# A change to a kernel

A Trainium2 kernel in Tile for eight cores. Each change is traced through the code before it is run; then its result is given, and at the end why.

## The inputs

From the reference program:

~~~python
D_MODEL = 1024
BATCH = 1
SEQ = 1024
DEPTH = 2
DEC_BATCH = 1
DEC_SEQ = 256
PAST_LEN = 128
N_MIXERS = 2
N_ATTN_LAYERS = (DEPTH + 1) // 2
N_SSM_LAYERS = DEPTH // 2
GROUP_PATTERNS = ((128, 1), (512, 4), (2048, 16))
N_ATT_GROUPS = len(GROUP_PATTERNS)
HEADS_PER_GROUP = 16
HEAD_DIM = 64
ATT_WIDTH = HEADS_PER_GROUP * HEAD_DIM
ATT_IN_COLS = N_ATT_GROUPS * 3 * ATT_WIDTH + ATT_WIDTH
ROPE_THETA = 10000.0
SSM_WIDTH = D_MODEL
SSM_GROUP = 16
SSM_GROUPS = SSM_WIDTH // SSM_GROUP
SSM_STATE = 64
SSM_CHUNK = 128
DT_MIN = 0.001
DT_MAX = 0.1
NORM_EPS = 1e-6
kernel_name = "hybrid_dilated_attn_s5_encoder"
~~~

The reference program's inputs, by name, type and shape, before any split over the cores:

~~~text
x_prompt: bfloat16 [1, 1024, 1024]
x_sample: bfloat16 [1, 256, 1024]
attn_norm: bfloat16 [1, 1024]
attn_w_in: bfloat16 [1, 1024, 10240]
attn_w_out: bfloat16 [1, 1024, 1024]
ssm_norm: bfloat16 [1, 1024]
ssm_w_in: bfloat16 [1, 1024, 2048]
ssm_a_re: bfloat16 [1, 2, 64, 64]
ssm_a_im: bfloat16 [1, 2, 64, 64]
ssm_log_step: bfloat16 [1, 2, 64]
ssm_b_re: bfloat16 [1, 2, 64, 64, 16]
ssm_b_im: bfloat16 [1, 2, 64, 64, 16]
ssm_c_re: bfloat16 [1, 2, 64, 16, 64]
ssm_c_im: bfloat16 [1, 2, 64, 16, 64]
ssm_d: bfloat16 [1, 1024]
ssm_w_glu: bfloat16 [1, 1024, 1024]
ssm_b_glu: bfloat16 [1, 1024]
ssm_w_out: bfloat16 [1, 1024, 1024]
final_norm: bfloat16 [1024]
~~~

## The kernel

This version passes the check below. Parts that the changes do not touch are left out, as marked.

~~~python
import math
import numpy as np
import concourse.bass as bass
import concourse.tile as tile
from concourse.libnrt import PhysicalAddress, get_dma_mask_from_physical
from concourse.replica_groups import logical_to_physical_core_id
from concourse import mybir
F32 = mybir.dt.float32
BF = mybir.dt.bfloat16
H = mybir.dt.float16
AF = mybir.ActivationFunctionType
ALU = mybir.AluOpType
X = mybir.AxisListType.X
D = 1024
KC = 8
TP, TS = 1024, 256
T = TP + TS
NEG = -1.0e30
ALL8 = ("core_a", "core_b", "hbm")
GROUPS = [list(range(8))]
ET = mybir.EngineType
EPS = 1e-6
def input_shard_spec():
    g = (None, None, ALL8)
    return {
        "x_prompt": (None, ALL8, None),
        "x_sample": (None, ALL8, None),
        "ssm_a_re": g + (None,),
        "ssm_a_im": g + (None,),
        "ssm_log_step": g,
        "ssm_b_re": g + (None, None),
        "ssm_b_im": g + (None, None),
        "ssm_c_re": g + (None, None),
        "ssm_c_im": g + (None, None),
        "ssm_d": (None, ALL8),
    }
class Seg:
    def __init__(self, seq, g):
        self.seq, self.g = seq, g
        self.off = 0 if seq == 0 else TP
        self.S = TP if seq == 0 else TS
        self.dil = (1, 4, 16)[g]
        self.L = self.S // self.dil
        self.banded = self.L >= 128
        if self.banded:
            self.nt = self.L // 128
            self.cols = [(c, t) for c in range(self.dil) for t in range(self.nt)]
            self.vt = []
            for c in range(self.dil):
                b = [0] + list(range(64, self.L, 128)) + [self.L]
                self.vt += [(c, b[i], b[i + 1]) for i in range(len(b) - 1)]
            self.w = min(256, self.L)
            if self.nt == 2:
                self.w = 192
        else:
            self.cols = list(range(self.S // 128))
            self.vt = [(j, 0, 128) for j in self.cols]
            self.w = 128
        self.ncol = len(self.cols)
    def toks(self, ap, c, lo, hi):
        if self.banded:
            return ap[:, self.dil * lo + c:self.dil * (hi - 1) + c + 1:self.dil]
        st = self.ncol
        return ap[:, st * lo + c:st * (hi - 1) + c + 1:st]
    def q(self, ap, col):
        if self.banded:
            c, t = self.cols[col]
            return self.toks(ap, c, 128 * t, 128 * t + 128)
        return self.toks(ap, col, 0, 128)
    def win(self, col):
        if self.banded:
            c, t = self.cols[col]
            lo, hi = max(0, 128 * t - 64), min(self.L, 128 * t + 192)
            return lo, hi, lo - (128 * t - 64)
        return 0, 128, 256 if self.L == 64 else 384
    def k(self, ap, col):
        lo, hi, _ = self.win(col)
        return self.toks(ap, self.cols[col][0] if self.banded else col, lo, hi)
    def blocks(self, col):
        if not self.banded:
            return [(0, 128, col)]
        c, t = self.cols[col]
        lo, hi, _ = self.win(col)
        mid = 128 * t + 64
        base = c * (self.nt + 1)
        return [(0, mid - lo, base + t), (mid - lo, hi - mid, base + t + 1)]
SEGS = {(s, g): Seg(s, g) for s in range(2) for g in range(3)}
def consts():
    c = {}
    inv = 10000.0 ** (-np.arange(0, 64, 2, dtype=np.float64) / 64)
    inv = inv.astype(np.float32)
    ang = np.arange(TP, dtype=np.float32)[:, None] * inv[None, :]
    cs = np.tile(np.concatenate([np.cos(ang).T[:, :512], np.sin(ang).T[:, :512], np.cos(ang).T[:, 512:], np.sin(ang).T[:, 512:]], 1), (4, 1))
    c["cs"] = cs
    p = np.arange(128)[:, None]
    k = np.arange(256)[None, :] - p
    band = np.where((k >= 0) & (k <= 128), 0.0, NEG)
    q = np.arange(128)
    b64 = np.where(q[:, None] % 2 == q[None] % 2, 0.0, NEG)
    b16 = np.where(q[:, None] % 8 == q[None] % 8, 0.0, NEG)
    c["mask"] = np.concatenate([band, b64, b16], 1)
    gf = [np.arange(n)[None, :] // d == p for n, d in ((512, 4), (1024, 8), (256, 2))]
    c["gf"] = np.concatenate(gf, 1)
    ms = [p % d == np.arange(d)[None] for d in (4, 8, 2)]
    c["ms"] = np.concatenate(ms, 1)
    E = np.zeros((128, 8, 240))
    for g in range(8):
        for cc in range(16):
            E[16 * g + cc, g, 112 + cc] = 1
    c["E"] = E.reshape(128, -1)
    nv = np.zeros((2, 17))
    nv[0, :8] = np.arange(7, -1, -1)
    nv[1, :8] = np.arange(8)
    nv[0, 8:] = np.arange(9)
    nv[1, 8:] = np.arange(8, -1, -1)
    kv = np.concatenate([np.arange(128), np.arange(32)])
    sg = np.ones((128, 1))
    sg[:64, 0] = -1
    c["f32s"] = np.concatenate([np.tile(nv.reshape(1, -1), (128, 1)), np.tile(kv[None], (128, 1)), sg,
                                np.full((128, 1), np.pi / 2), np.full((128, 1), EPS)], 1)
    c["bo"] = p % 32 == q[None] % 32
    c["id"] = np.eye(128)
    c["d16"] = np.arange(16)[:, None] == np.arange(128)[None] % 16
    return c
DBG = None
def kernel(tc, ins, outs):
    import ml_dtypes
    nc = tc.nc
    V, A, G, PE, SP = nc.vector, nc.scalar, nc.gpsimd, nc.tensor, nc.sync
    C = consts()
    I32 = mybir.dt.int32
    def dbg(name, t, shape, dt):
        if DBG is not None:
            d = nc.dram_tensor("dbg_" + name, list(shape), dt)
            SP.dma_start(out=d[:], in_=t)
    def load_const(pool, name, dt, q=SP):
        a = C[name].astype({BF: ml_dtypes.bfloat16, H: np.float16, F32: np.float32}[dt])
        t = pool.tile(list(a.shape), dt, name="k_" + name)
        q.dma_start(out=t[:], in_=nc.inline_tensor(a, name="c_" + name)[:, :])
        return t
    def rsqrt(pool, y, x, shape, nm):
        t = pool.tile(shape, F32, name="rt" + nm)[:]
        A.activation(out=y, in_=x, func=AF.Abs_reciprocal_sqrt, scale=1.0 / D, bias=epst)
        V.tensor_scalar(out=x, in0=x, scalar1=1.0 / D, scalar2=EPS, op0=ALU.mult, op1=ALU.add)
        V.tensor_tensor(out=t, in0=y, in1=y, op=ALU.mult)
        V.scalar_tensor_tensor(out=t, in0=t, scalar=-0.5, in1=x, op0=ALU.mult, op1=ALU.mult)
        V.scalar_tensor_tensor(out=y, in0=t, scalar=1.5, in1=y, op0=ALU.add, op1=ALU.mult)
    def tt(e, out, in0, in1, op=ALU.mult):
        e.tensor_tensor(out=out, in0=in0, in1=in1, op=op)
    MAGIC = 12582912.0
    DG = 16
    pid = SP.partition_id()
    from contextlib import ExitStack
    with ExitStack() as es:
        K = es.enter_context(tc.sbuf_pool(name="keep", bufs=1))
        B = es.enter_context(tc.sbuf_pool(name="big", bufs=1))
        xo = K.tile([128, D], BF, name="xo")
        xos = K.tile([32, D], BF, name="xos")
        idb = K.tile([128, 128], BF, name="idb")
        idh = K.tile([128, 128], H, name="idh")
        gTb = K.tile([128, 3, KC], BF, name="gTb")
        gT = K.tile([128, 3, KC], F32, name="gT")
        g1, g2 = gT[:, 0], gT[:, 1]
        fs = K.tile([128, 197], F32, name="fs")
        nvv = fs[:, 0:34].rearrange("p (d n) -> p d n", d=2)
        kv, sgn, hpi, epst = fs[:, 34:194], fs[:, 194:195], fs[:, 195:196], fs[:, 196:197]
        yT = K.tile([128, 8, 160], BF, name="yT")
        yAll = K.tile([128, 8, 160], BF, name="yAll")
        bg = K.tile([128, KC], F32, name="bg")
        zer = K.tile([128, 512], H, name="zer")
        ones = K.tile([128, 128], BF, name="ones")
        def load_vec(i, nm):
            with nc.allow_non_contiguous_dma(reason="small"):
                SP.dma_start(out=gTb[:, i], in_=ins[nm][0, :].rearrange("(k p) -> p k", p=128))
        def cdram(name, dt):
            a = C[name].astype({BF: ml_dtypes.bfloat16, H: np.float16, F32: np.float32}[dt])
            return nc.inline_tensor(a, name="c_" + name)[:, :]
        Wb = K.tile([128, DG, 128], BF, name="Wb")
        Wb2 = K.tile([128, DG, 128], BF, name="Wb2")
        Wc = K.tile([128, DG, 9, 16], BF, name="Wc")
        Wc2 = K.tile([128, DG, 9, 16], BF, name="Wc2")
        M0 = K.tile([128, 8, 128], BF, name="M0")
        ck = K.tile([128, DG, 160], BF, name="ck")
        sk = K.tile([128, DG, 160], BF, name="sk")
        rho = K.tile([128, DG], F32, name="rho")
        xTp = B.tile([128, KC, TP], H, name="xTp", tag="a")
        xTs = B.tile([128, KC, TS], H, name="xTs", tag="a2")
        QK = B.tile([128, 8, T], H, name="QK", tag="b")
        Wall = B.tile([128, KC, 10, 128], BF, name="Wall", tag="c")
        PO = {}
        off = 0
        for key, S_ in SEGS.items():
            PO[key] = (off, S_.ncol, S_.w)
            off += 2 * S_.ncol * S_.w
        Pall = B.tile([128, off], H, name="Pall", tag="p")
        R = B.tile([128, 8192], H, name="R", tag="r")
        def P(s, g):
            o, n, w = PO[s, g]
            return Pall[:, o:o + 2 * n * w].rearrange("p (h n w) -> p h n w", h=2, n=n)
        wsrc = ins["attn_w_in"][0].rearrange("(k p) n -> p k n", p=128)
        QG = {("q", 0): 0, ("q", 1): 1, ("k", 0): 2, ("k", 1): 3, ("q", 2): 4, ("k", 2): 5,
              ("v", 0): 6, ("v", 1): 7, ("v", 2): 8, "z": 9}
        def load_slots(lo, hi):
            for key, i in QG.items():
                if lo <= i < hi:
                    base = 9 * D if key == "z" else (3 * key[1] + "qkv".index(key[0])) * D
                    SP.dma_start(out=Wall[:, :, i, :], in_=wsrc[:, :, bass.ds(pid * 128 + base, 128)])
        def a2a(dst, src):
            with tc.collective(replica_groups=GROUPS, shared_outs=[dst[:]], sems=1) as cc:
                inc = cc.remote_dma_broadcast_einops(dst[:], src[:], remote_sem=cc.sems[0], rearrange="R p S c -> S p R c")
                cc.wait_inc(cc.sems[0], inc, acquire=[dst[:]])
        def load_wt(name, lo, hi, tag):
            t = B.tile([128, KC, hi - lo], BF, name=f"w_{name}{lo}", tag=tag)
            SP.dma_start(out=t[:], in_=ins[name][0].rearrange("(k p) n -> p k n", p=128)[:, :, lo:hi])
            return t
        LW = {}
        def tail_loads():
            LW["wz"] = load_wt("ssm_w_in", D, 2 * D, "b")
            LW["wo"] = load_wt("attn_w_out", 0, D, "a")
            LW["wi"] = load_wt("ssm_w_in", 0, D, "c")
            Ec = LW["Ec"] = B.tile([128, 1920], BF, name="Ec", tag="a2")
            SP.dma_start(out=Ec[:], in_=cdram("E", BF))
        def exchange_y():
            a2a(yAll, yT)
            LW["w2"] = load_wt("ssm_w_out", 0, D, "r")
            wg = LW["wg"] = B.tile([128, KC, D], BF, name="wg", tag="p")
            G.tensor_copy(out=wg[:, 0, 0:1], in_=yAll[:, 0, 0:1])
            SP.dma_start(out=wg[:], in_=ins["ssm_w_glu"][0].rearrange("(k p) n -> p k n", p=128))
        PS = es.enter_context(tc.psum_pool(name="ps1", bufs=1))
        def mm_tile(nm="mm", dt=F32, n=512):
            return PS.tile([128, n], dt, name=nm, tag="mm", bufs=3)
        def st_tile(nm, shape, dt):
            return PS.tile(shape, dt, name=nm, tag="st", bufs=1)
        with tc.sbuf_pool(name="mid", bufs=1) as CT, tc.sbuf_pool(name="att", bufs=1) as AT:
            araw = CT.tile([16, 4, 64], BF, name="araw")
            lsb = CT.tile([128, DG], BF, name="lsb")
            xm = CT.tile([128, KC, 160], H, name="xm", tag="xm")
            Bs = CT.tile([128, 2, DG, 16], BF, name="Bs")
            dT16 = CT.tile([16, 8], BF, name="dT16")
            d16 = CT.tile([16, 128], F32, name="d16")
            cr = CT.tile([128, 2, 3, 64], BF, name="craw")
            mask = AT.tile([128, 512], BF, name="mask")
            gf = AT.tile([128, 1792], BF, name="gf")
            ms = AT.tile([128, 14], F32, name="ms")
            def pall(o, n, dt):
                w = n * (2 if dt in (F32, I32) else 1)
                v = Pall[:, o:o + w]
                return v if dt == H else v.bitcast(dt)
            wvs = []
            def repack(slots, act=False):
                wv = AT.tile([128, KC, 2, 128], BF, name="wv", bufs=2)
                for gg_ in range(2):
                    for hh_ in range(2):
                        c0 = 64 * gg_ + 32 * hh_
                        (A.copy if act else V.tensor_copy)(
                            out=wv[:, :, :, c0:c0 + 32],
                            in_=Wall[:, :, slots[gg_], 64 * hh_:64 * hh_ + 64].rearrange("p k (f c) -> p k f c", f=2))
                wvs.append(wv)
# ... lines 259 to 270 left out
            ss = CT.tile([128, 2], F32, name="ss")
            rr = CT.tile([128, 2], F32, name="rr")
# ... lines 273 to 277 left out
            for _ in range(14):
                PE.matmul(wm[:], zer[:, 0:128], zer[:], start=True, stop=True)
            A.activation(out=junk, in_=xo[:], func=AF.Square, accum_out=ss[:, 0:1])
            V.tensor_tensor_reduce(out=xss, in0=xos[:], in1=xos[:], scale=1.0, scalar=0.0, op0=ALU.mult, op1=ALU.add,
                                   accum_out=ss[0:32, 1:2])
            V.tensor_copy(out=idh[:], in_=idb[:])
            V.tensor_copy(out=gT[:, 0], in_=gTb[:, 0])
            rsqrt(CT, rr[:], ss[:], [128, 2], "a")
# ... lines 286 to 288 left out
            for kk in range(2):
                ps = mm_tile("tr", H, 640)
                for i in range(4):
                    k = 4 * kk + i
                    PE.transpose(ps[:, 160 * i:160 * i + 128], xs[:, 128 * k:128 * k + 128], idh[:])
                    PE.transpose(ps[:, 160 * i + 128:160 * i + 160], xss[:, 128 * k:128 * k + 128], idh[0:32, 0:32])
                for i in range(4):
                    k = 4 * kk + i
                    if kk:
                        A.activation(out=xm[:, k, :], in_=ps[:, 160 * i:160 * i + 160], func=AF.Copy, scale=g1[:, k:k + 1])
                    else:
                        V.tensor_scalar(out=xm[:, k, :], in0=ps[:, 160 * i:160 * i + 160], scalar1=g1[:, k:k + 1], scalar2=None, op0=ALU.mult)
            with tc.collective(replica_groups=GROUPS, shared_outs=[xTp[:], xTs[:]], sems=3) as cc:
                xp4 = xTp[:].rearrange("p k (r t) -> p k r t", t=128)
                xs4 = xTs[:].rearrange("p k (r t) -> p k r t", t=32)
                incs = []
                for i, (dst, src) in enumerate(((xp4[:, 0:4], xm[:, 0:4, 0:128]), (xp4[:, 4:8], xm[:, 4:8, 0:128]), (xs4, xm[:, :, 128:160]))):
                    incs.append(cc.remote_dma_broadcast_einops(dst, src, remote_sem=cc.sems[i], repeat="R p k t -> S p k R t"))
                for i, dst in enumerate((xp4[:, 0:4], xp4[:, 4:8], xs4)):
                    cc.wait_inc(cc.sems[i], incs[i], acquire=[dst])
            G.memset(R[:, 0:1], 0.0)
            G.memset(mask[:, 0:1], 0.0)
# ... lines 311 to 317 left out
            with nc.allow_non_contiguous_dma(reason="small"):
                for i, (a_, b_) in enumerate((("ssm_b_re", "ssm_b_im"), ("ssm_b_im", "ssm_b_re"))):
                    for hh, nm in enumerate((a_, b_)):
                        SP.dma_start(out=Bs[64 * hh:64 * hh + 64, i], in_=ins[nm][0].rearrange("d g p c -> p (d g) c"))
                SP.dma_start(out=dT16[:], in_=ins["ssm_d"][0].rearrange("(g c) -> c g", c=16))
            for d in range(2):
                for i, nm in enumerate(("ssm_c_re", "ssm_c_im", "ssm_c_re")):
                    SP.dma_start(out=cr[:, d, i, :], in_=ins[nm][0, d].rearrange("g c p -> (g c) p"))
            SP.dma_start(out=d16[:], in_=cdram("d16", F32))
# ... lines 327 to 334 left out
            are = CT.tile([128, DG], F32, name="are")
            aim = CT.tile([128, DG], F32, name="aim")
# ... lines 337 to 340 left out
            dt_ = CT.tile([128, DG], F32, name="dt")
            A.activation(out=dt_[:], in_=lsb[:], func=AF.Exp)
            ldr = CT.tile([128, DG], F32, name="ldr")
            tt(V, ldr[:], are[:], dt_[:])
            ldi = CT.tile([128, DG], F32, name="ldi")
            tt(V, ldi[:], aim[:], dt_[:])
            def frac(dst, src, shape, nm, t=None, e=V):
                if t is None:
                    t = CT.tile(shape, F32, name="fr" + nm)[:]
                e.tensor_scalar(out=t, in0=src, scalar1=MAGIC, scalar2=-MAGIC, op0=ALU.add, op1=ALU.add)
                tt(e, dst, src, t, ALU.subtract)
            turns = CT.tile([128, DG], F32, name="turns")
            V.tensor_scalar(out=turns[:], in0=ldi[:], scalar1=1.0 / (2 * math.pi), scalar2=None, op0=ALU.mult)
            frac(turns[:], turns[:], [128, DG], "a")
            turn8 = CT.tile([128, DG], F32, name="turn8")
            V.tensor_scalar(out=turn8[:], in0=turns[:], scalar1=8.0, scalar2=None, op0=ALU.mult)
            frac(turn8[:], turn8[:], [128, DG], "b")
            TW = 6.283185
            def trig(dst_c, dst_s, arg, shape, nm, t, e=V):
                frac(arg, arg, shape, nm, t, e)
                A.activation(out=dst_s, in_=arg, func=AF.Sin, scale=TW)
                A.activation(out=arg, in_=arg, func=AF.Abs)
                A.activation(out=dst_c, in_=arg, func=AF.Sin, scale=-TW, bias=hpi)
            pw_m = CT.tile([128, DG, 17], F32, name="pw_m", tag="u2")
            pw_a = CT.tile([128, DG, 17], F32, name="pw_a", tag="u1")
# ... lines 366 to 371 left out
            pr = CT.tile([128, DG, 17], F32, name="pr")
            pi = CT.tile([128, DG, 17], F32, name="pi")
            trig(pr[:], pi[:], pw_a[:], [128, DG, 17], "p", pall(0, 272, F32).rearrange("p (g k) -> p g k", k=17))
            t1 = CT.tile([128, DG], F32, name="t1")
            t2 = CT.tile([128, DG], F32, name="t2")
            den = CT.tile([128, DG], F32, name="den")
# ... lines 378 to 387 left out
            def chirp(d):
                karg, t, d8 = kargs[d]
                V.tensor_scalar(out=t, in0=karg, scalar1=MAGIC, scalar2=-MAGIC, op0=ALU.add, op1=ALU.add)
                tt(G, karg, karg, t, ALU.subtract)
                A.activation(out=sk[:, d8], in_=karg, func=AF.Sin, scale=TW)
                A.activation(out=karg, in_=karg, func=AF.Abs)
                A.activation(out=ck[:, d8], in_=karg, func=AF.Sin, scale=-TW, bias=hpi)
            chirp(0)
            repack((2, 3), True)
            BLK = ((0, 512), (512, 512), (1024, 256))
            last = {"n": 0}
            def xk(k, o, n):
                return xTp[:, k, o:o + n] if o < TP else xTs[:, k, o - TP:o - TP + n]
# ... lines 401 to 416 left out
            def proj(pt, wv, f, o, n, ks):
                for k in ks:
                    PE.matmul(pt[:, 0:n], wv[:, k, f, :], xk(k, o, n), start=(k == 0), stop=(k == KC - 1))
            def proj_rope(wv, outs_):
                for o, n in BLK:
                    for f in range(2):
                        pt = mm_tile()
                        for k in range(KC):
                            PE.matmul(pt[:, 0:n], wv[:, k, f, :], xk(k, o, n), start=(k == 0), stop=(k == KC - 1))
                            if k < KC - 1:
                                yield n
                        rope(f, pt, o, n, outs_)
                        yield n
            nat = AT.tile([128, 3, 10, 2, 2], F32, name="nat")
            stA = AT.tile([128, 80], F32, name="stA")
            stB = AT.tile([128, 3, 80], BF, name="stB")
            stD = AT.tile([128, 2, 80], F32, name="stD")
            SO = {(0, 1): (0, 32, 8), (0, 2): (32, 64, 8), (1, 1): (64, 72, 2), (1, 2): (72, 80, 2)}
            def stv(t, s, g):
                a, b, n = SO[s, g]
                return t[..., a:b].rearrange("p (q h c) -> p q h c", h=2, c=n)
            def stat(s, g, col, q, h):
                if g == 0:
                    return nat[:, 0, 8 * s + col, q, h:h + 1]
                return stv(stA[:], s, g)[:, q, h, col:col + 1]
            scb = [PS.tile([128, 2, 256], F32, name="sc", tag="sc", bufs=4) for _ in range(4)]
            def quad(tiles):
                todo = []
                last["q"] = last.get("q", 1) ^ 1
                for f in range(2):
                    for i, (s, g, h, col) in enumerate(tiles):
                        S_ = SEGS[s, g]
# ... lines 449 to 464 left out
            VT = {}
            def values(g):
                for s in range(2):
                    S_ = SEGS[s, g]
                    nv = len(S_.vt)
                    vt = AT.tile([128, nv, 128], H, name=f"V{s}{g}")
# ... lines 471 to 491 left out
            sz = AT.tile([128, T], H, name="sz")
            def gate():
                for o, n in BLK:
                    ps = mm_tile()
                    for k in range(KC):
                        PE.matmul(ps[:, 0:n], Wall[:, k, 9, :], xk(k, o, n), start=(k == 0), stop=(k == KC - 1))
                        yield n
                    A.activation(out=sz[:, o:o + n], in_=ps[:, 0:n], func=AF.Tanh, scale=0.5)
                    V.scalar_tensor_tensor(out=sz[:, o:o + n], in0=sz[:, o:o + n], scalar=1.0, in1=ps[:, 0:n], op0=ALU.add, op1=ALU.mult)
            def advance(gen, cols):
                n = 0
                while n < cols:
                    c = next(gen, None)
                    if c is None:
                        return
                    n += c
            ALL = 10 ** 9
# ... lines 509 to 526 left out
            nr = CT.tile([128, DG], F32, name="nr")
            ni = CT.tile([128, DG], F32, name="ni")
# ... lines 529 to 531 left out
            fr = CT.tile([128, DG], F32, name="fr")
            fi = CT.tile([128, DG], F32, name="fi")
# ... lines 534 to 543 left out
            dbg("QA0", QK[:, 0], [128, T], H)
            repack((4, 5), True)
            from itertools import chain
            sh = [128, DG, 16]
            def bc(t):
                return t[:].unsqueeze(2).to_broadcast(sh)
            Bb1 = CT.tile(sh, F32, name="Bb1")
            Bb2 = CT.tile(sh, F32, name="Bb2")
            u1 = CT.tile(sh, F32, name="u1", tag="u1")
            u2 = CT.tile(sh, F32, name="u2", tag="u2")
# ... lines 554 to 559 left out
            Bbb = CT.tile(sh, BF, name="Bbb")
            G.tensor_copy(out=Bbb[:], in_=Bb1[:])
            Cs = CT.tile([128, 2, DG, 16], F32, name="Cs")
            pre = []
            for d in range(2):
                for i in range(2):
                    def ctr(d=d, i=i):
                        ps = st_tile("pc", [128, 128], BF)
                        PE.transpose(ps[:], cr[:, d, i:i + 2, :].rearrange("p a b -> p (a b)"), idb[:])
                        A.activation(func=AF.Copy, out=Cs[:, i, 8 * d:8 * d + 8, :], in_=ps[:].rearrange("p (g c) -> p g c", c=16))
                    pre.append(ctr)
            midt = []
            ropeB = proj_rope(wvs[2], [(4, 0, 64), (6, 64, 128)])
            work = chain(values(0), values(1), gate(), values(2))
            def power_tables():
                y2_ = CT.tile([128, DG, 8], F32, name="y2_")
                G.tensor_scalar(out=y2_[:], in0=pi[:, :, 0:8], scalar1=sgn, scalar2=None, op0=ALU.mult)
                x1_ = CT.tile([128, DG, 9], F32, name="x1_")
                G.tensor_scalar(out=x1_[:], in0=pr[:, :, 8:17], scalar1=sgn, scalar2=-1.0, op0=ALU.mult, op1=ALU.mult)
                s4, s5 = [128, 4, 8, 16], [128, 4, 9, 16]
                for q in range(4):
                    d4 = slice(4 * q, 4 * q + 4)
                    wt = CT.tile(s5, F32, name="wt", tag="wt")[:, :, 0:8]
                    wu = CT.tile(s5, F32, name="wu", tag="wu")[:, :, 0:8]
                    wtb = CT.tile([128, 4, 128], BF, name=f"wtb{q}")
# ... lines 585 to 587 left out
                    def tr(d4=d4, wtb=wtb):
                        ps = st_tile("pw", [128, 512], BF)
                        for i in range(4):
                            PE.transpose(ps[:, 128 * i:128 * i + 128], wtb[:, i, :], idb[:])
                        pv4 = ps[:].rearrange("p (g x) -> p g x", x=128)
                        A.activation(func=AF.Copy, out=Wb[:, d4, :], in_=pv4)
                        G.tensor_copy(out=Wb2[:, d4, 0:64], in_=Wb[:, d4, 64:128])
                        G.tensor_scalar(out=Wb2[:, d4, 64:128], in0=Wb[:, d4, 0:64], scalar1=-1.0, scalar2=None, op0=ALU.mult)
                    midt.append(tr)
                    vt_ = CT.tile(s5, F32, name="vt_", tag="wt")
                    vu = CT.tile(s5, F32, name="vu", tag="wu")
# ... lines 599 to 612 left out
            dTf = CT.tile([16, 8], F32, name="dTf")
            V.tensor_copy(out=dTf[:], in_=dT16[:])
            Kc = CT.tile([16, 8, 240], BF, name="Kc", tag="xm")
            k0 = CT.tile([16, 8, 16], F32, name="k0")
            for q in range(2):
                for d in range(2):
                  def kcs(q=q, d=d):
                    ps = st_tile("pk", [16, 512], F32)
                    for i in range(4):
                        dg = 8 * d + 4 * q + i
                        PE.matmul(ps[:, 128 * i:128 * i + 128], Bbb[:, dg, :],
                                  Wc[:, dg, d:d + 8, :].rearrange("p a b -> p (a b)"), start=True, stop=True)
                    pv4 = ps[:].rearrange("p (g x) -> p g x", x=128)
                    g4 = slice(4 * q, 4 * q + 4)
                    if d == 0:
                        A.activation(func=AF.Copy, out=Kc[:, g4, 128:240], in_=pv4[:, :, 16:128])
                        tt(V, k0[:, g4], d16[:, 0:16].unsqueeze(1).to_broadcast([16, 4, 16]), dTf[:, g4].unsqueeze(2).to_broadcast([16, 4, 16]))
                        tt(V, k0[:, g4], k0[:, g4], pv4[:, :, 0:16], ALU.add)
                    else:
                        A.activation(func=AF.Copy, out=Kc[:, g4, 0:112], in_=pv4[:, :, 0:112])
                        tt(V, Kc[:, g4, 112:128], k0[:, g4], pv4[:, :, 112:128], ALU.add)
                  midt.append(kcs)
# ... lines 635 to 645 left out
            GF = {(0, 1): (0, 4, 0), (0, 2): (512, 8, 4), (1, 1): (1536, 2, 12), (1, 2): (1536, 2, 12)}
            F = R[:, 0:3840].rearrange("p (g t) -> p g t", g=3)
            def weights():
# ... lines 649 to 653 left out
                for s in range(2):
                    nT = 8 if s == 0 else 2
                    for g in (1, 2):
                        o, nd, mo = GF[s, g]
                        ps = st_tile("fw", [128, nT, 4, nd], F32)
                        a0, b0, n0 = SO[s, g]
                        for t in range(nT):
                            oo = o + 128 * (t % 4 if (s, g) == (0, 1) else t)
                            for r in range(3):
                                rhs = stB[:, r, a0:b0].rearrange("p (q c) -> p q c", c=n0)
                                if (s, g) == (0, 1):
                                    rhs = rhs[:, :, t // 4::2]
                                PE.matmul(ps[:, t], gf[:, oo:oo + 128], rhs, start=(r == 0), stop=(r == 2))
                        tmp = AT.tile([128, 32, 8], F32, name="fwt", bufs=2)[:, 0:4 * nT, 0:nd]
# ... lines 668 to 670 left out
                bmin = AT.tile([128, 10, 2], F32, name="bmin")
                tt(V, bmin[:], nat[:, 0, :, 0, :], nat[:, 1, :, 0, :], ALU.min)
                tt(V, bmin[:], bmin[:], nat[:, 2, :, 0, :], ALU.min)
                ef = AT.tile([128, 3, 10, 2], F32, name="ef")
# ... lines 675 to 678 left out
                dd = AT.tile([128, 3, 10, 2], F32, name="dd")
                tt(V, dd[:], ef[:], nat[:, :, :, 1, :])
                den = AT.tile([128, 10, 2], F32, name="den_")
# ... lines 682 to 684 left out
                fh = AT.tile([128, 3, 10, 2], H, name="fh")
# ... lines 686 to 689 left out
                fl += [[(g, t) for g in range(3)] for t in (8, 9)]
                for k, lst in enumerate(fl):
                    ps = OB["F"][:] if k % 2 else st_tile("F", [128, 512], F32)[:]
                    for n, (g, t) in enumerate(lst):
                        for h in range(2):
                            PE.matmul(ps[64 * h:64 * h + 64, 128 * n:128 * n + 128], fh[:, g, t, h:h + 1].to_broadcast([128, 64]), idh[:],
                                      start=True, stop=True, skip_group_check=True, tile_position=(0, 64 * h))
                    g, t = lst[0]
                    if k < 6:
                        dst, src = F[:, g, 128 * t:128 * t + 512], ps
                    else:
                        dst, src = F[:, :, 128 * t:128 * t + 128], ps[:, 0:384].rearrange("p (g t) -> p g t", g=3)
                    if k % 2:
                        V.tensor_copy(out=dst, in_=src)
                    else:
                        A.activation(out=dst, in_=src, func=AF.Copy)
                    for g, t in lst:
                        if g == 2:
                            tt(G, F[:, 2, 128 * t:128 * t + 128], F[:, 2, 128 * t:128 * t + 128], sz[:, 128 * t:128 * t + 128])
                    yield
            tmc = [R[:, 3840 + 512 * j:4352 + 512 * j] for j in range(4)]
            acc = R[:, 5888:7168]
            def combine(g, b_, o_, n):
                c0 = 512 * b_
                a_, t_ = acc[:, c0:c0 + n], tmc[last["c"] % 4][:, 0:n]
                if g == 0:
                    tt(V, a_, o_, F[:, 0, c0:c0 + n])
                    return
                last["c"] += 1
                tt(V, t_, o_, F[:, g, c0:c0 + n])
                if g == 1:
                    tt(V, a_, a_, t_, ALU.add)
                    tt(V, a_, a_, sz[:, c0:c0 + n])
                else:
                    y_ = yT[:, :, 128:160] if b_ == 2 else yT[:, 4 * b_:4 * b_ + 4, 0:128]
                    r_ = 8 if b_ == 2 else 4
                    tt(V, y_, a_.rearrange("p (r t) -> p r t", r=r_), t_.rearrange("p (r t) -> p r t", r=r_), ALU.add)
            last["c"] = 0
            def zero_bank(b_):
                PE.matmul(b_, zer[:, 0:128], zer[:], start=True, stop=False, skip_group_check=True)
            OB = {}
            def banks(s, g):
                if (s, g) == (1, 1):
                    return [OB[1, 0][0][:, 256:512]]
                if s == 1 and g == 0:
                    l = OB[1, 0] = [OB["F"]]
                elif s == 1:
                    l = [scb[2][:].rearrange("p a b -> p (a b)")]
                elif g == 1:
                    l = [scb[2][:].rearrange("p a b -> p (a b)"), scb[3][:].rearrange("p a b -> p (a b)")]
                else:
                    l = [mm_tile("o"), mm_tile("o")]
                for t in l:
                    zero_bank(t[:, 0:512])
                if (s, g) == (0, 0):
                    OB["F"] = mm_tile("o")
                return [t[:, 0:256] if s else t[:, 0:512] for t in l]
            batches = []
            for s, g in ((0, 0), (0, 1), (1, 0), (1, 1), (1, 2), (0, 2)):
                    S_ = SEGS[s, g]
                    blks = [(col,) + b for col in range(S_.ncol) for b in S_.blocks(col)]
                    for m in (128, 64):
                        lst = [b for b in blks if b[2] == m]
                        batches += [(s, g, m, lst[b0:b0 + 4]) for b0 in range(0, len(lst), 4)]
            def flip(i):
                s, g, m, part = batches[i]
                ps = scb[i % 2][:].rearrange("p a b -> p (a b)").bitcast(H).rearrange("p (a h q) -> p a h q", a=4, h=2)
                for jj, (col, co, w, vi) in enumerate(part):
                    for h in range(2):
                        PE.transpose(ps[0:m, jj, h, :], P(s, g)[:, h, col, co:co + w], idh[:])
                PT = AT.tile([128, 4, 2, 128], H, name="PT", bufs=3)
                n_ = len(part)
                if i % 2 or i < 4:
                    A.activation(out=PT[0:m, 0:n_], in_=ps[0:m, 0:n_], func=AF.Copy)
                else:
                    V.tensor_copy(out=PT[0:m, 0:n_], in_=ps[0:m, 0:n_])
                return PT
            def attend(i, PT, only=None):
                s, g, m, part = batches[i]
                S_ = SEGS[s, g]
                for jj, (col, co, w, vi) in enumerate(part):
                    if s == 1:
                        pieces = [(ob[0], lambda a: S_.q(a, col), 0, 128)]
                    elif g == 0:
                        pieces = [(ob[col // 4], lambda a: a[:, 128 * (col % 4):128 * (col % 4) + 128], 0, 128)]
                    elif g == 1:
                        c, t = S_.cols[col]
                        pieces = [(ob[t], lambda a: a[:, c::4], 0, 128)]
                    else:
                        pieces = [(ob[b_], lambda a: a[:, col::8], 64 * b_, 64) for b_ in range(2)]
                    for (bank, vw, q0, qn) in pieces if only is None else pieces[only:only + 1]:
                        for h in range(2):
                            dst = bank[64 * h:64 * h + 64, :]
                            PE.matmul(vw(dst), VT[s, g][0:m, vi, 64 * h:64 * h + 64], PT[0:m, jj, h, q0:q0 + qn],
                                      start=False, stop=False, skip_group_check=True, tile_position=(0, 64 * h))
                if only is None and (i + 1 == len(batches) or batches[i + 1][0:2] != (s, g)):
                    for b_, o_ in enumerate(ob):
                        todo.append((g, 2 if s else b_, o_, 256 if s else 512))
            wgen = weights()
            next(wgen)
            todo = []
            ready = False
            prev = None
            cur = None
            ob = None
            for i in range(len(batches)):
                PT = flip(i)
                for _ in range(1 if i < 2 else 2):
                    ready = next(wgen, True) or ready
                while ready and todo:
                    combine(*todo.pop(0))
                if prev is not None:
                    if batches[i - 1][0:2] != cur:
                        cur = batches[i - 1][0:2]
                        ob = banks(*cur)
                    attend(i - 1, prev)
                prev, prev2 = PT, prev
                if i == len(batches) - 2:
                    held = PT
                    cur = batches[i][0:2]
                    PTn = flip(i + 1)
                    ob = banks(*cur)
# ... lines 812 to 828 left out
        with tc.sbuf_pool(name="ph2", bufs=1) as P2, \
# ... lines 830 to 835 left out
            def pt():
                last["b"] += 1
                return ring[(last["b"] - 1) % len(ring)]
            def v3(ps, n):
                return ps[:, 0:160 * n].rearrange("p (a t) -> p a t", t=160)
            def clear(ps, n=512):
                PE.matmul(ps[:, 0:n], zer[:, 0:128], zer[:, 0:n], start=True, stop=False, skip_group_check=True)
            def hold(ps, n):
                for _ in range(n):
                    PE.matmul(ps[:], zer[:, 0:128], zer[:], start=True, stop=True, skip_group_check=True)
            warm = P2.tile([128, 2], F32, name="warm")
            A.activation(out=warm[:, 0:1], in_=ones[:, 0:1], func=AF.Abs_reciprocal_sqrt)
            x1h = P2.tile([128, 8, 128], BF, name="x1h")
            x1l = P2.tile([128, 8, 128], BF, name="x1l")
            x1s = P2.tile([128, 8, 32], F32, name="x1s")
            xg = P2.tile([128, 8, 160], BF, name="xg")
            sq = P2.tile([128, 8, 160], BF, name="sq")
            xb = [pt() for _ in range(3)]
            for ps, (a, b) in zip(xb, N3):
                clear(ps)
                for n in range(a, b):
                    c0 = 160 * (n - a)
                    PE.matmul(ps[:, c0:c0 + 128], xo[:, 128 * n:128 * n + 128], idb[:], start=False, stop=False, skip_group_check=True)
                    PE.matmul(ps[:, c0 + 128:c0 + 160], xos[:, 128 * n:128 * n + 128], idb[0:32, 0:32], start=False, stop=False, skip_group_check=True)
            pss = pt()
            hold(pss, 4)
            for ps, (a, b) in zip(xb, N3):
                for n in range(a, b):
                    c0 = 160 * (n - a)
                    for k in range(KC):
                        PE.matmul(ps[:, c0:c0 + 160], wo[:, k, 128 * n:128 * n + 128], yAll[:, k, :], start=False, stop=(k == KC - 1), skip_group_check=True)
                pv = v3(ps, b - a)
                tt(V, xg[:, a:b], pv, g2[:, a:b].unsqueeze(2).to_broadcast([128, b - a, 160]))
                A.activation(out=sq[:, a:b], in_=pv, func=AF.Square)
            uS = P2.tile([128, 8, 160], BF, name="uS")
            uA = P2.tile([128, 8, 160], BF, name="uA")
            sz2 = P2.tile([128, 8, 160], BF, name="sz2")
            rB = P2.tile([128, 160], F32, name="rB")
            sB = P2.tile([128, 160], F32, name="sB")
            rb_t = P2.tile([128, 160], F32, name="rb_t")
            def project(w_, a, b):
                ps = pt()
                for n in range(a, b):
                    c0 = 160 * (n - a)
                    for k in range(KC):
                        PE.matmul(ps[:, c0:c0 + 160], w_[:, k, 128 * n:128 * n + 128], xg[:, k, :], start=(k == 0), stop=(k == KC - 1))
                return ps
            def rb3(a, b):
                return rB[:].unsqueeze(1).to_broadcast([128, b - a, 160])
# ... lines 885 to 887 left out
            for ka, kb in N3:
                for p_, (a, b) in zip(ub, N3):
                    for n in range(a, b):
                        c0 = 160 * (n - a)
                        for k in range(ka, kb):
                            PE.matmul(p_[:, c0:c0 + 160], wi[:, k, 128 * n:128 * n + 128], xg[:, k, :], start=False, stop=(k == 7), skip_group_check=True)
                    if kb == 8 and a == 0:
                        for n in range(8):
# ... lines 896 to 905 left out
            for ps, (a, b) in zip(xb, N3):
                A.activation(out=x1h[:, a:b], in_=v3(ps, b - a)[:, :, 0:128], func=AF.Copy)
                A.activation(out=x1s[:, a:b], in_=v3(ps, b - a)[:, :, 128:160], func=AF.Copy)
                tt(V, x1l[:, a:b], v3(ps, b - a)[:, :, 0:128], x1h[:, a:b], ALU.subtract)
            def gate2(ps, a, b):
                zf = R2.tile([128, 480], F32, name="zf", bufs=1)
                zv = zf[:, 0:160 * (b - a)]
                tt(V, v3(zf, b - a), v3(ps, b - a), rb3(a, b))
                th = R2.tile([128, 480], F32, name="th", bufs=1)
                A.activation(out=th[:, 0:160 * (b - a)], in_=zv, func=AF.Tanh, scale=0.5)
                V.scalar_tensor_tensor(out=sz2[:, a:b].rearrange("p a b -> p (a b)"), in0=th[:, 0:160 * (b - a)], scalar=1.0, in1=zv, op0=ALU.add, op1=ALU.mult)
# ... lines 917 to 920 left out
            rt = P2.tile([128, DG, 160], F32, name="rt")
            G.tensor_copy(out=rt[:], in_=rho[:].unsqueeze(2).to_broadcast([128, DG, 160]))
            h1 = P2.tile([128, DG, 160], BF, name="h1")
            h2 = P2.tile([128, DG, 160], BF, name="h2")
# ... lines 925 to 931 left out
            U = P2.tile([128, 8, 160], BF, name="U")
            for half in range(2):
                tl = [pt() for _ in range(4)]
                for j in range(8):
                    for rt_ in range(4):
                        g = 2 * rt_ + half
                        rs = slice(32 * rt_, 32 * rt_ + 32)
                        PE.matmul(tl[rt_][:, 0:160], E3[rs, g, 112 - 16 * j:240 - 16 * j], uflat[rs, j, :], start=(j == 0), stop=(j == 7), tile_position=(32 * rt_, 0))
                for rt_ in range(4):
                    g = 2 * rt_ + half
                    pv_ = tl[rt_][:, 0:160].rearrange("p (r k) -> p r k", k=20)
                    for o_, i_ in ((U[:, g, 0:128].rearrange("p (r k) -> p r k", k=16), pv_[:, :, 0:16]),
                                   (U[:, g, 128:160].rearrange("p (r k) -> p r k", k=4), pv_[:, :, 16:20])):
                        if rt_ % 2:
                            A.activation(out=o_, in_=i_, func=AF.Copy)
                        else:
                            V.tensor_copy(out=o_, in_=i_)
            Y = P2.tile([128, 8, 160], BF, name="Y")
            order = [0, 2, 4, 6, 1, 3, 5, 7]
            stg = {}
            def drive(g):
                dgs = slice(g, g + 9, 8)
                pp = [pt(), pt()]
                for i, w in ((1, Wb2), (0, Wb)):
                    PE.matmul(pp[i][:, 0:160], w[:, g, :], U[:, g, :], start=True, stop=True, skip_group_check=True)
                    PE.matmul(pp[i][:, 160:288], w[:, 8 + g, :], U[:, g, 0:128][:, ::-1], start=True, stop=True, skip_group_check=True)
                    PE.matmul(pp[i][:, 288:320], w[:, 8 + g, :], U[:, g, 128:160][:, ::-1], start=True, stop=True, skip_group_check=True)
                s2 = R2.tile([128, 2, 160], BF, name="s2", bufs=3)
                A.activation(out=s2[:], in_=v3(pp[1], 2), func=AF.Copy)
                s1 = R2.tile([128, 2, 160], BF, name="s1", bufs=3)
                A.activation(out=s1[:], in_=v3(pp[0], 2), func=AF.Copy)
                m2 = R2.tile([128, 2, 160], BF, name="m2", bufs=3)
                tt(G if g in (2, 6, 3) else V, m2[:], s2[:], sk[:, dgs, :])
                m1 = R2.tile([128, 2, 160], BF, name="m1", bufs=3)
                tt(V, m1[:], s1[:], ck[:, dgs, :])
                stg[g] = (m1, m2)
            def combine2(g):
                m1, m2 = stg[g]
                pa = pt()
                for i, m in enumerate((m1, m2)):
                    PE.matmul(pa[:, 0:320], idb[:], m[:].rearrange("p a b -> p (a b)"), start=(i == 0), stop=(i == 1))
                stg[g] = pa
            def scan(g):
                dgs = slice(g, g + 9, 8)
                pa = stg[g]
                gg = R2.tile([128, 2, 160], BF, name="gg", bufs=3)
                for d in range(2):
                    V.tensor_tensor_scan(out=gg[:, d, :], data0=rt[:, 8 * d + g, :], data1=pa[:, 160 * d:160 * d + 160], initial=0.0, op0=ALU.mult, op1=ALU.add)
                tt(V, h1[:, dgs, 1:160], gg[:, :, 0:159], ck[:, dgs, 0:159])
                tt(V if g == 7 else G, h2[:, dgs, 1:160], gg[:, :, 0:159], sk[:, dgs, 0:159])
            def emit(g):
                ps = pt()
                PE.matmul(ps[:, 0:160], M0[:, g, :], U[:, g, :], start=True, stop=False, skip_group_check=True)
                for hh, wc in ((h1, Wc), (h2, Wc2)):
                    PE.matmul(ps[:, 0:160], wc[:, g, 1:9, :].rearrange("p a b -> p (a b)"), hh[:, g, :], start=False, stop=False, skip_group_check=True)
                    wb_ = wc[:, 8 + g, 0:8, :].rearrange("p a b -> p (a b)")
                    PE.matmul(ps[:, 0:128], wb_, hh[:, 8 + g, 0:128][:, ::-1], start=False, stop=False, skip_group_check=True)
                    PE.matmul(ps[:, 128:160], wb_, hh[:, 8 + g, 128:160][:, ::-1], start=False, stop=(hh is h2), skip_group_check=True)
                A.activation(out=Y[:, g, :], in_=ps[:, 0:160], func=AF.Gelu_apprx_tanh)
            glS = P2.tile([128, 8, 160], BF, name="glS")
            glA = P2.tile([128, 8, 160], BF, name="glA")
            gj = glS[:].rearrange("p r (k j) -> p j r k", j=8)
            def gather_y(g):
                for i2 in range(2):
                    for rt_ in range(4):
                        i = 2 * rt_ + i2
                        rs = slice(32 * rt_, 32 * rt_ + 32)
                        PE.matmul(tl[rt_][:, 160 * i2:160 * i2 + 160], E3[rs, i, 112 - 16 * g:240 - 16 * g], Y[rs, g, :], start=False, stop=False,
                                  skip_group_check=True, tile_position=(32 * rt_, 0))
            held = []
            zsb = [R2.tile([128, 480 - 160 * i], F32, name=f"zsb{i}", bufs=1) for i in range(2)]
            def z_part(it):
                i, part = (it - 1) // 3 + 1, (it - 1) % 3
                if it < 1 or i > 2:
                    return
                a, b = N3[i]
                if part == 0:
                    zb[i] = pt()
                    hold_bank()
                for n in range(a + part, min(a + part + 1, b)):
                    c0 = 160 * (n - a)
                    for k in range(KC):
                        PE.matmul(zb[i][:, c0:c0 + 160], wz[:, k, 128 * n:128 * n + 128], xg[:, k, :], start=(k == 0), stop=(k == KC - 1))
                if a + part + 1 == b:
                    A.activation(out=zsb[i - 1][:, 0:160 * (b - a)], in_=zb[i][:, 0:160 * (b - a)], func=AF.Copy)
                    free_banks()
            def hold_bank():
                k_ = (last["b"] - 1) % len(ring)
                held.append(ring.pop(k_))
                last["b"] = k_
            def free_banks():
                last["b"] %= len(ring)
                ring[last["b"]:last["b"]] = held
                last["b"] += len(held)
                del held[:]
# ... lines 1027 to 1065 left out
            FP = B.tile([128, 8192], BF, name="FP", tag="c")
# ... lines 1067 to 1070 left out
            fnT = P2.tile([128, KC], BF, name="fnT")
# ... lines 1072 to 1077 left out
            for a, b in N3:
# ... lines 1079 to 1083 left out
                for n in range(a, b):
                    c0 = 160 * (n - a)
                    th = R2.tile([128, 160], F32, name="th2")
# ... lines 1087 to 1089 left out
            def out_k(k, hf):
                PE.matmul(px2[hf][:], vv[:, k, 0:128], w2[:, k, 512 * hf:512 * hf + 512], start=False, stop=(k == 7), skip_group_check=True)
# ... lines 1092 to 1101 left out
            ss2 = P2.tile([128, 4], F32, name="ss2")
            nt = P2.tile([128, 4], F32, name="nt")
# ... lines 1104 to 1110 left out
            finA = B.tile([128, 8, D], BF, name="finA", tag="b")
# ... lines 1112 to 1115 left out
            def newton(y, x, t):
                tt(V, t, y, y)
                V.scalar_tensor_tensor(out=t, in0=t, scalar=-0.5, in1=x, op0=ALU.mult, op1=ALU.mult)
                V.scalar_tensor_tensor(out=y, in0=t, scalar=1.5, in1=y, op0=ALU.add, op1=ALU.mult)
            x2s = P2.tile([128, 8, 32], F32, name="x2s")
            sqs = P2.tile([128, 8, 32], BF, name="sqs")
            fT = P2.tile([128, 8, 32], BF, name="fT")
            rs = P2.tile([128, 3, 32], F32, name="rs")
# ... lines 1124 to 1160 left out
~~~

## The check

Each version is built for the chip and then run in the instruction-level simulator with its race detector on. The run must end, and the outputs must be finite and agree with the reference within bounds. A version can fail by a data race, a semaphore race, a deadlock, NaN or inf, wrong values, a read of memory that it has not written, or a refusal by the build. The simulator fills memory that was never written with NaN and refuses most reads of bytes that still belong to an earlier tile. Tile gives a tile its slot at its first write; tiles of one tag take their slots in the order in which the code first writes them, while other ready work may be reordered; a deadlock over slots is found when the kernel is built.

## Change 1, to the kernel above

~~~diff
--- before.py
+++ after.py
@@ -47,7 +47,7 @@
             self.cols = [(c, t) for c in range(self.dil) for t in range(self.nt)]
             self.vt = []
             for c in range(self.dil):
-                b = [0] + list(range(64, self.L, 128)) + [self.L]
+                b = [0] + list(range(64, self.L, 128)) + [self.L] if self.nt > 2 else list(range(0, self.L + 1, 128))
                 self.vt += [(c, b[i], b[i + 1]) for i in range(len(b) - 1)]
             self.w = min(256, self.L)
             if self.nt == 2:
@@ -78,12 +78,14 @@
         return self.toks(ap, self.cols[col][0] if self.banded else col, lo, hi)
     def blocks(self, col):
         if not self.banded:
-            return [(0, 128, col)]
+            return [(0, 0, 128, col)]
         c, t = self.cols[col]
+        if self.nt == 2:
+            return [(64 * t, 0, 128, 2 * c + t), (-64, 64, 128, 2 * c) if t else (128, 0, 64, 2 * c + 1)]
         lo, hi, _ = self.win(col)
         mid = 128 * t + 64
         base = c * (self.nt + 1)
-        return [(0, mid - lo, base + t), (mid - lo, hi - mid, base + t + 1)]
+        return [(0, 0, mid - lo, base + t), (mid - lo, 0, hi - mid, base + t + 1)]
 SEGS = {(s, g): Seg(s, g) for s in range(2) for g in range(3)}
 def consts():
     c = {}
@@ -748,26 +750,27 @@
             for s, g in ((0, 0), (0, 1), (1, 0), (1, 1), (1, 2), (0, 2)):
                     S_ = SEGS[s, g]
                     blks = [(col,) + b for col in range(S_.ncol) for b in S_.blocks(col)]
-                    for m in (128, 64):
-                        lst = [b for b in blks if b[2] == m]
-                        batches += [(s, g, m, lst[b0:b0 + 4]) for b0 in range(0, len(lst), 4)]
+                    lst = sorted(blks, key=lambda b: b[3] - b[2] < 128)
+                    batches += [(s, g, lst[b0:b0 + 4]) for b0 in range(0, len(lst), 4)]
             def flip(i):
-                s, g, m, part = batches[i]
+                s, g, part = batches[i]
                 ps = scb[i % 2][:].rearrange("p a b -> p (a b)").bitcast(H).rearrange("p (a h q) -> p a h q", a=4, h=2)
-                for jj, (col, co, w, vi) in enumerate(part):
+                o_, n_, w_ = PO[s, g]
+                for jj, (col, co, r0, r1, vi) in enumerate(part):
                     for h in range(2):
-                        PE.transpose(ps[0:m, jj, h, :], P(s, g)[:, h, col, co:co + w], idh[:])
+                        c0 = o_ + (h * n_ + col) * w_ + co
+                        PE.transpose(ps[:, jj, h, :], Pall[:, c0:c0 + 128], idh[:])
                 PT = AT.tile([128, 4, 2, 128], H, name="PT", bufs=3)
                 n_ = len(part)
                 if i % 2 or i < 4:
-                    A.activation(out=PT[0:m, 0:n_], in_=ps[0:m, 0:n_], func=AF.Copy)
+                    A.activation(out=PT[:, 0:n_], in_=ps[:, 0:n_], func=AF.Copy)
                 else:
-                    V.tensor_copy(out=PT[0:m, 0:n_], in_=ps[0:m, 0:n_])
+                    V.tensor_copy(out=PT[:, 0:n_], in_=ps[:, 0:n_])
                 return PT
             def attend(i, PT, only=None):
-                s, g, m, part = batches[i]
+                s, g, part = batches[i]
                 S_ = SEGS[s, g]
-                for jj, (col, co, w, vi) in enumerate(part):
+                for jj, (col, co, r0, r1, vi) in enumerate(part):
                     if s == 1:
                         pieces = [(ob[0], lambda a: S_.q(a, col), 0, 128)]
                     elif g == 0:
@@ -780,8 +783,8 @@
                     for (bank, vw, q0, qn) in pieces if only is None else pieces[only:only + 1]:
                         for h in range(2):
                             dst = bank[64 * h:64 * h + 64, :]
-                            PE.matmul(vw(dst), VT[s, g][0:m, vi, 64 * h:64 * h + 64], PT[0:m, jj, h, q0:q0 + qn],
-                                      start=False, stop=False, skip_group_check=True, tile_position=(0, 64 * h))
+                            PE.matmul(vw(dst), VT[s, g][r0:r1, vi, 64 * h:64 * h + 64], PT[r0:r1, jj, h, q0:q0 + qn],
+                                      start=False, stop=False, skip_group_check=True, tile_position=(r0, 64 * h))
                 if only is None and (i + 1 == len(batches) or batches[i + 1][0:2] != (s, g)):
                     for b_, o_ in enumerate(ob):
                         todo.append((g, 2 if s else b_, o_, 256 if s else 512))
~~~

### Trace

1. The hunks in diff order.
 - `self.vt`: key-tile boundaries when `nt` is at most 2. It touches the `VT` shapes.
 - `blocks`: tuples become (co, r0, r1, vi). Segments with `nt == 2` get offsets 64t, 128 and -64.
 - `batches`: one list per segment with the full blocks first, so the batch count and the parity of `scb[i % 2]` change.
 - `flip`: every transpose reads 128 columns of `Pall` directly, and all 128 rows of `ps` go to `PT`.
 - `attend`: operands are cut to `r0:r1`, and `tile_position=(r0, 64 * h)` replaces row 0.

2. Which segments change? `L = S // dil` gives (0,0): 1024, nt 8; (0,1): 256, nt 2; (1,0): 256, nt 2; the others are unbanded. The conditional governs the whole sum, so nt 8 keeps [0,64,192,...,960,1024]. For nt 2 the list is [0,128,256], two key tiles per c. `VT` for (0,1) shrinks from 12 to 8 entries, and for (1,0) from 3 to 2. Part of `values` is left out; its internal grouping is not judged.

3. Do the new blocks pair the right keys?
 - With t=0, `win` gives keys 0..191 at P columns 0..191. Block (0,0,128,2c) pairs keys 0..127 with V tile 2c. Block (128,0,64,2c+1) puts keys 128..191 in rows 0..63, matching rows 0..63 of V tile 2c+1.
 - With t=1, keys 64..255 sit at columns 0..191. Block (64,0,128,2c+1) gives keys 128..255. Block (-64,64,128,2c) puts columns 0..63 into rows 64..127, which are keys 64..127, matching those rows of V tile 2c.
 Each key is used once, so the arithmetic is right.

4. Do the overruns leave the segment? For nt 2, `co=128` at t=0 reads 64 columns of column (c,1) of the same head; `co=-64` at t=1 reads the last 64 columns of (c,0). Both neighbours hold scores of the same segment. The offsets are (0,0) 0..4095, (0,1) 4096..7167, (0,2) 7168..9215, (1,0) 9216..9983, so nothing leaves `Pall`. The unwanted rows are cut away by `PT[r0:r1, ...]`.

5. The edge column of (0,0) is different. For t=7, `lo=832`, `hi=1024`, so 192 columns form the window in a 256-wide slot. Its block is (128,0,64,8). The old read was columns 128..191; the new one is 128..255. For h=0 the extra columns are 1984..2047 of `Pall`, and for h=1 they are 4032..4095. Has anything written them? `trig(... pall(0, 272, F32) ...)` covers only 0..543. `quad` and the lines defining `kargs` are partly left out, so another scratch write cannot be confirmed or excluded.

6. Could such bytes reach the output? In a transpose, row i of `ps` comes from column i, so bad values would lie in rows 64..127. `attend` takes `PT[0:64]` for this block. The output is shielded, but the transpose and the copy into `PT` still read the bytes. This remains a possible unwritten read or intermediate NaN, not settled by the printed lines.

7. Batch schedule. (0,0) has 16 blocks, 4 batches (5 before); (0,1) has 16, 4 batches; (1,0) has 4, 1 batch (2 before); (1,1) and (1,2) one each; (0,2) two. The total is 13, formerly 15. Indices: (0,0) 0..3, (0,1) 4..7, (1,0) 8, (1,1) 9, (1,2) 10, (0,2) 11..12. The branch `i == len(batches) - 2` still meets the first (0,2) batch, at 11.

8. Does the shorter schedule starve `weights`? After the initial `next`, the loop makes 1+1+2*10 = 22 calls by i=11, where (1,2) zeroes `scb[2]`. The printed part shows eight yields in the `fl` loop; other yields may be left out. At i=9, where (1,0) zeroes `OB["F"]`, 18 calls have been made. Eight visible yields leave ample room, so nothing printed shows a late `combine`. `PT` with three buffers keeps its flip-then-attend distance.

9. Are the `flip` operands legal? `ps` is [128,4,2,128] fp16 in one 2 KiB bank; each transpose writes 128 contiguous even elements from a 256-byte boundary, so pairing is sound. `ps[:, 0:n_]` is written in full by the transposes. The reassignment of `n_` follows its last use in `c0`.

10. Are the `attend` operands legal? With r0=64, both `VT[64:128, ...]` and `PT[64:128, ...]` start at partition 64 and the row position is 64; output starts at 64h. The Trainium skill's TensorE page requires the tile position to match these start partitions, and it does. Accumulation still follows `zero_bank`, so no flag changes.

11. Do different row tiles now write one bank? The old position was always row 0. In (0,1) the pieces use `ob[t]`: the r0=0 half blocks have t=0 and go to `scb[2]`; the r0=64 half blocks have t=1 and go to `scb[3]`. The banks differ, so that pair closes.

12. The same question for (1,0). With s=1, `pieces = [(ob[0], lambda a: S_.q(a, col), 0, 128)]` for both columns, and `banks(1, 0)` returns one bank, `OB["F"]`. Batch 8 after sorting is:
 - col 0 (0,0,128,0)
 - col 1 (64,0,128,1)
 - col 0 (128,0,64,1)
 - col 1 (-64,64,128,0)
 The last four matmuls are at (0,0), (0,64), (64,0), (64,64), each of 64 rows and 128 columns. The first and third write partitions 0..63 of `OB["F"]`, columns 0..127 and 128..255; the second and fourth do so on partitions 64..127.

13. Is anything between them? They are adjacent on TensorE, and their inputs `PT` and `VT` are ready together. The skill's PSUM page says different row tiles cannot access one bank at the same time, and that two such writes into one bank and quadrant raise a collision; disjoint columns do not help. The TensorE page has row tiles starting about 4 ns apart, while 128 columns stream for over 50 ns. One matmul of another column tile between does not separate them. Tile gives two TensorE instructions queue order only, which does not suffice across row tiles. Program-order completion does not prevent the overlap.

14. The printed kernel elsewhere gives each row tile its own bank: the `U` loop and `gather_y` write `tl[rt_]`. No such separation exists for (1,0).

15. Weighing: the key mapping, overruns for nt 2 and batch indices hold. The extra columns of (0,0) col 7 are met earlier in the run, but their state depends on left-out lines and their rows are discarded. The row-tile pair in batch 8 follows wholly from printed lines and is present on every schedule. The forecast is a PSUM bank conflict between the row-0 and row-64 matmuls into `OB["F"]`, with doubt about whether the check detects two TensorE writes as such.

Verdict before the run: it fails with a data race (chance of passing: 35 in 100).

### Result

The version failed with a data race.

~~~text
concourse.bass_interp.WorkerRaceCondition: Worker process crashed during simulation: 1 (exit code 1), 2 (exit code 1), 3 (exit code 1), 4 (exit code 1), 5 (exit code 1), 6 (exit code 1), 7 (exit code 1), 8 (exit code 1)
Worker 1 raised bass_rust.PsumBankConflict: PSUM bank conflict (core 0): PE WRITE(o_1365) and the earlier PE WRITE(o_1365) both use PSUM bank 1, partitions 0-31, and nothing orders them: the earlier instruction is PE instruction #1748 and engine PE is only synchronized with PE instructions through #1712. PSUM collision: two Tensor Engine matmuls from different row tiles (stationary operands at SBUF partitions 0 and 64, tiling mode 64x64) write the same PSUM bank quadrant (partitions 0-63 and 0-63) without ordering. The PE array runs different row tiles of one tiling mode concurrently; on trn2  [cut]
Prior Instruction I-1641 :  PE Matmult out=[dt.float32@o_1365_set:[[512, 64], [1, 128]]] in=[dt.float16@PT_1612_set+512:[[1024, 64], [1, 128]], dt.float16@V10_792_set+128:[[256, 64], [1, 64]]] start_tensor_calc=False stop_tensor_calc=False tile_size=(64, 64) tile_position=(0, 0) ldweights=False  layer=timed_kernel
Current Instruction I-1643 :  PE Matmult out=[dt.float32@o_1365_set+128:[[512, 64], [1, 128]]] in=[dt.float16@PT_1612_set+66304:[[1024, 64], [1, 128]], dt.float16@V10_792_set+16384:[[256, 64], [1, 64]]] start_tensor_calc=False stop_tensor_calc=False tile_size=(64, 64) tile_position=(64, 0) ldweights=False  layer=timed_kernel
Prior Instruction Traceback:
File "kernel.py", line 808, in kernel
attend(i - 1, prev)
File "kernel.py", line 786, in attend
PE.matmul(vw(dst), VT[s, g][r0:r1, vi, 64 * h:64 * h + 64], PT[r0:r1, jj, h, q0:q0 + qn],
~~~

## Trying a fix

Steps 12 and 13 found it: I-1641 and I-1643, at tile_position (0, 0) and (64, 0), are the first and third half-block matmuls of batch 8, V10_792, both writing o_1365, which is `OB["F"]`, PSUM bank 1. The message is cut after "on trn2".

~~~diff
--- before.py
+++ after.py
@@ -767,4 +767,7 @@
                 else:
                     V.tensor_copy(out=PT[:, 0:n_], in_=ps[:, 0:n_])
+                for jj, b in enumerate(part):
+                    if s == 1 and b[2]:
+                        G.memset(PT[0:b[2], jj], 0.0)
                 return PT
             def attend(i, PT, only=None):
@@ -774,4 +777,5 @@
                     if s == 1:
                         pieces = [(ob[0], lambda a: S_.q(a, col), 0, 128)]
+                        r0 = 0
                     elif g == 0:
                         pieces = [(ob[col // 4], lambda a: a[:, 128 * (col % 4):128 * (col % 4) + 128], 0, 128)]
~~~

In (1, 0) the block of col 1 now spans rows 0 to 127 at row position 0; its unwanted `PT` rows are zero, so keys 0 to 63 add nothing. No row-64 tile remains in `OB["F"]`. The old kernel already mixed 64-row and 128-row matmuls there at row 0. Segment (0, 1) keeps separate banks. The memset follows the copy by dependency. The left-out tail after the batch loop, not reached before, is the remaining risk. Chance of passing: 83 in 100.

The patched version passed the check.

The run confirms that the pair in `OB["F"]` was the fault and that the left-out tail passes; the patched version was not run on a chip. The patch cures it: no row-64 tile writes that bank, and zero rows keep the sums. Segment (1,0) keeps its two key tiles and its single batch. Given up is the 64-row cut of one block, replaced by 128 rows and a `G.memset` between copy and use. No other printed place needs mending.

## Why change 1 failed

The deciding rule stands in the message and on the Trainium skill's PSUM page: different row tiles of one tiling mode may not write one bank and quadrant unordered, disjoint columns included. Before the change `tile_position=(0, 64 * h)` kept every block at row position 0. The fault is real on a chip too: that page reports error 1004 for such writes at four or more columns, and here there are 128.

The trace in hindsight. Steps 12 and 13 decided it and hold. Step 11 correctly cleared (0,1): its row tiles go to `scb[2]` and `scb[3]`, and the patched version keeps that split. Step 8's eight yields rested on left-out lines, since the start of `fl` is not printed. The doubt of steps 5 and 6, columns 1984..2047 and 4032..4095 of `Pall`, is settled for the simulator: the patched version reads the same columns for (0,0) and passes. Step 15's doubt whether the check sees two TensorE writes is settled by the message.

To carry over. When a change starts some matmul operands at partition 64 instead of 0, list for each segment which PSUM bank every row tile writes. Two different row tiles of one tiling mode writing the same bank and quadrant need an ordering beyond the TensorE queue, even at disjoint columns.
